# A change to a kernel

A Trainium2 kernel in raw Bass. Each change is traced through the code before it is run; then its result is given, and at the end why.

## The inputs

From the reference program:

~~~python
D_MODEL = 1024
BATCH = 1
SEQ = 512
DEPTH = 1
DEC_BATCH = 1
DEC_SEQ = 64
PAST_LEN = 256
CHUNK = 64
Q_BLOCK = 128
MLA_HEADS = 4
QK_NOPE = 128
QK_ROPE = 64
V_HEAD = 128
Q_LORA = 768
KV_LORA = 256
ROPE_BASE = 10000.0
GMLP_HEADS = 4
GMLP_HEAD_DIM = 128
GMLP_CHUNK = 128
MLA_WIDTH = MLA_HEADS * V_HEAD
GMLP_WIDTH = GMLP_HEADS * GMLP_HEAD_DIM
D_MIX = MLA_WIDTH + GMLP_WIDTH
D_IN = Q_LORA + KV_LORA + QK_ROPE + 2 * GMLP_WIDTH
PEER_HEADS = 8
N_KEYS = 128
N_EXPERTS = N_KEYS * N_KEYS
PEER_TOPK = 16
D_KEY = 256
PEER_BLOCK = 128
DEEPNORM_ALPHA = (2 * DEPTH) ** 0.25
DEEPNORM_BETA = (8 * DEPTH) ** -0.25
EPS = 1e-6
NEG = -1e30
kernel_name = 'hymba_mla_gmlp_peer_deepnorm_stream_step'
_drawn_inputs = setup_inputs
def setup_inputs(seed: int = 0) -> dict:
    key = jax.random.key(seed)
    ks = iter(jax.random.split(key, 40))
    def nrm(shape, s=1.0):
        return jax.random.normal(next(ks), shape, jnp.float32) * s
    L = DEPTH
    D = D_MODEL
    return {
        'x_prompt': nrm((BATCH, SEQ, D)),
        'x_sample': nrm((DEC_BATCH, DEC_SEQ, D)),
        'cache_ckv': nrm((L, DEC_BATCH, PAST_LEN, KV_LORA)),
        'cache_krope': nrm((L, DEC_BATCH, PAST_LEN, QK_ROPE)),
        'c_prompt': nrm((BATCH, D)),
        'c_sample': nrm((DEC_BATCH, D)),
        'ln_in_g': 1.0 + nrm((D,), 0.05),
        'ln_in_b': nrm((D,), 0.02),
        'w_ada': nrm((L, D, 6 * D), 0.2 * D ** -0.5),
        'b_ada': nrm((L, 6 * D), 0.01),
        'w_in': nrm((L, D, D_IN), D ** -0.5),
        'g_q': 1.0 + nrm((L, Q_LORA), 0.05),
        'g_kv': 1.0 + nrm((L, KV_LORA), 0.05),
        'w_uq': nrm((L, Q_LORA, MLA_HEADS * (QK_NOPE + QK_ROPE)), Q_LORA ** -0.5),
        'w_uk': nrm((L, KV_LORA, MLA_HEADS * QK_NOPE), KV_LORA ** -0.5),
        'w_uv': nrm((L, KV_LORA, MLA_HEADS * V_HEAD), DEEPNORM_BETA * KV_LORA ** -0.5),
        'g_v': 1.0 + nrm((L, GMLP_WIDTH), 0.05),
        'b_v': nrm((L, GMLP_WIDTH), 0.02),
        'w_s': nrm((L, GMLP_HEADS, GMLP_CHUNK, GMLP_CHUNK), 0.5 * GMLP_CHUNK ** -0.5),
        'b_s': 1.0 + nrm((L, GMLP_HEADS, GMLP_CHUNK), 0.01),
        'g_out_a': 1.0 + nrm((L, MLA_WIDTH), 0.05),
        'g_out_b': 1.0 + nrm((L, GMLP_WIDTH), 0.05),
        'w_o': nrm((L, D_MIX, D), DEEPNORM_BETA * D_MIX ** -0.5),
        'ln1_g': 1.0 + nrm((L, D), 0.05),
        'ln1_b': nrm((L, D), 0.02),
        'w_pq': nrm((L, D, PEER_HEADS * D_KEY), D ** -0.5),
        'sub_keys': nrm((L, PEER_HEADS, 2, N_KEYS, D_KEY // 2), (D_KEY // 2) ** -0.5),
        'peer_u': nrm((L, N_EXPERTS, D), D ** -0.5),
        'peer_v': nrm((L, N_EXPERTS, D), DEEPNORM_BETA),
        'ln2_g': 1.0 + nrm((L, D), 0.05),
        'ln2_b': nrm((L, D), 0.02),
    }
def setup_inputs(seed=0):
    import zlib
    import numpy as np
    out = dict(_drawn_inputs(seed))
    spreads = {}
    factors = {'b_v': 2.973, 'b_s': 3.676, 'ln2_b': 2.773}
    for name, (base, spread) in spreads.items():
        noise = np.random.default_rng([zlib.crc32(name.encode()), seed]).standard_normal(out[name].shape)
        drawn = base * np.exp(spread * noise) if base else spread * noise
        out[name] = __import__('jax').numpy.asarray(drawn.astype(out[name].dtype))
    for name, factor in factors.items():
        out[name] = (out[name] * factor).astype(out[name].dtype)
    return out
~~~

## The kernel

This version passes the check below. Parts that the changes do not touch are left out, as marked.

~~~python
from contextlib import ExitStack
import concourse.bass as bass
from concourse import mybir
F32 = mybir.dt.float32
F32R = mybir.dt.float32r
U32 = mybir.dt.uint32
ALU = mybir.AluOpType
ACT = mybir.ActivationFunctionType
AX = mybir.AxisListType
P = 128
D = 1024
KD = D // P
SEQ, DEC, PAST = 512, 64, 256
T = SEQ + DEC
H = T // 2
# ... lines 16 to 20 left out
HEADS, NOPE, ROPE, VH = 4, 128, 64, 128
# ... lines 22 to 27 left out
PH, NK, TOPK = 8, 128, 16
HP = 2 * PH
# ... lines 30 to 40 left out
C_ID, C_PERM, C_COS, C_SIN, C_IOTA = 0, P, 2 * P, 2 * P + T, 2 * P + 2 * T
# ... lines 42 to 49 left out
GS = 64
NG = ND // GS
GROUP = 4
NB = NK
NGR = NB // GROUP
PER = 2 * SLOTS // NGR
GB = 4
RING = 4
ORDER = dict(ada=48, w_in=Z_N, w_uq=6, w_o=KD, w_pq=HP)
RING_AT, SPLIT_AT = {}, {}
_g = 0
for _name, _n in ORDER.items():
    RING_AT[_name] = _g
    SPLIT_AT[_name] = _g - ORDER["ada"]
    _g += _n
WIDTH = dict(ada=KD, w_in=KD, w_uq=QK, w_o=KD, w_pq=KD)
def wait(eng, sem, value):
    if not (isinstance(value, int) and value <= 0):
        eng.wait_ge(sem, value)
# ... lines 69 to 81 left out
class Step:
    def __init__(self, at, i=None, by=0):
        self.at, self.i, self.by = at, i, by
    def __call__(self, times=1, plus=0):
        at = self.at * times + plus
        if self.i is None:
            return at
        assert at >= 0
        return self.i * (self.by * times) + at if at else self.i * (self.by * times)
class Chain:
    def __init__(self, eng, sem):
        self.eng, self.sem, self.n = eng, sem, 0
    def __call__(self, ins):
        ins.then_inc(self.sem, 1)
        self.n += 1
        self.eng.wait_ge(self.sem, self.n)
def build(nc, a):
    with ExitStack() as ctx:
        def sem(name):
            return ctx.enter_context(nc.semaphore(name))
        base = 16512
        def at(name, shape, offset, dt=F32):
            return nc.alloc_sbuf_tensor_at(name, shape, dt, offset=base + offset)
# ... lines 105 to 113 left out
        assert base + o <= 229344, base + o
        R = regions
# ... lines 116 to 131 left out
        w_raw = at("w_raw", [P, RING, D], R["wraw"])
        w_hi = at("w_hi", [P, 2, D], R["wsplit"], F32R)
        w_lo = at("w_lo", [P, 2, D], R["wsplit"] + 8192, F32R)
        z = at("z", [P, Z_N, T], R["z"])
        x_tok = at("x_tok", [P, NT, D], R["z"])
# ... lines 137 to 154 left out
        B = R["z"]
        skT = at("skT_sb", [P, HP, NK], B)
        q_blk = at("q_blk", [P, 2, T], B + 8192)
        found = at("found", [P, 2, NPT, TOPK], B + 12800)
        found_i = at("found_i", [P, 2, NPT, TOPK], B + 13440, U32)
        scratch = at("scratch", [P, NK], B + 14080)
        piece = at("piece", [P, 2, NK, GS], B)
        hit = at("hit", [P, SLOTS, TOPK], B + 65536)
        o = B + 73728
# ... lines 164 to 180 left out
        expo = small("expo", [P, SLOTS])
        ssum = small("ssum", [P, 16])
        chosen = small("chosen", [P, 3, SLOTS])
        assert o <= B + 81920
# ... lines 185 to 196 stand in the diff
        ga_hi = at("ga_hi", [P, 2, GROUP, ND], B + 32768, F32R)
        ga_lo = at("ga_lo", [P, 2, GROUP, ND], B + 32768 + 2 * GA, F32R)
        gath = at("gath", [P, GB, D], B + 32768 + 4 * GA)
        assert 32768 + 4 * GA + GB * 4096 <= 86016
        h2_tok = at("h2_tok", [P, D], B + 86016)
        f_tok = at("f_tok", [P, D], B + 90112)
        g_in = at("g_in", [P, 2, NG, 2, GS], B + 94208)
        a_g = at("a_g", [P, 2, ND], B + 101376)
        ga32 = at("ga32", [P, 2, ND], B + 104960)
        act_v = at("act_v", [P, SLOTS], B + 108544)
# ... lines 207 to 212 stand in the diff
        perm = consts[:, C_PERM:C_PERM + P]
        cosT = consts[:, C_COS:C_COS + T]
        sinT = consts[:, C_SIN:C_SIN + T]
        iota = consts[:, C_IOTA:C_IOTA + NK]
        def vec(name, k):
            return vecs[:, VEC_AT[name] + k:VEC_AT[name] + k + 1]
        ps = ctx.enter_context(nc.psum_tensor("ps", [P, 8, 512], F32))
        s_const, s_vec, s_cache, s_ukv, s_gm, s_sk, s_gb = map(sem, "s_const s_vec s_cache s_ukv s_gm s_sk s_gb".split())
        s_x = [sem(f"x_landed{i}") for i in range(NT)]
        s_w = [sem(f"w_landed{i}") for i in range(RING)]
        s_dve, s_act = sem("own_dve"), sem("own_act")
        names = """ones silu adaused ada var std xn xT x0e mod h32 hhi hlo whi wlo wused evac
# ... lines 225 to 231 stand in the diff
        s_g = [sem(f"rows_landed{i}") for i in range(GB)]
        s_u = [sem(f"u_landed{i}") for i in range(2)]
        s_v = [sem(f"v_landed{i}") for i in range(2)]
        s_gi = [sem(f"gates_landed{i}") for i in range(2)]
        s_gw = [sem(f"gates_written{i}") for i in range(2)]
        gates = nc.dram_tensor("dense_gates", (NG, P, NK, GS), F32, kind="Internal").ap()
        block = ctx.enter_context(nc.Block())
        N_LIN = ORDER["w_in"] + ORDER["w_uq"] + ORDER["w_o"] + ORDER["w_pq"]
        END = {n: SPLIT_AT[n] + ORDER[n] for n in ORDER}
        def each_step(eng, step):
            mid = NGR // 2
            def pairs(first, end, half):
                with eng.Fori(0, (end - first) // 2) as i:
                    step(Step(first, i, 2), 1, half)
                    step(Step(first + 1, i, 2), 0, half)
            step(Step(0), 0, 0, "first")
            step(Step(1), 1, 0)
            step(Step(2), 0, 0)
            pairs(3, mid - 1, 0)
            step(Step(mid - 1), 1, 0, "turn")
            step(Step(mid), 0, 1)
            pairs(mid + 1, NGR - 1, 1)
# ... lines 254 to 263 stand in the diff
                width = WIDTH[name] * P
                g0, s0 = RING_AT[name], SPLIT_AT[name]
                def load(b, u):
                    slot = (g0 + u) % RING
                    if name == "ada" or (isinstance(b, int) and g0 + b - RING < ORDER["ada"]):
                        wait(sp, s["adaused"], b + g0 - RING + 1)
                    else:
                        wait(sp, s["wlo"], b + s0 - RING + 1)
                    sp.dma_start(w_raw[:, slot, 0:width], dram[b]).then_inc(s_w[slot], 16)
                in_steps(sp, ORDER[name], RING, load)
            for name in ORDER:
                stream(name, a[name])
            for q in range(NG):
                sp.wait_ge(s["gst"], GS // 4 * (q + 1))
                sp.dma_start(gates[q], piece[:, q % 2]).then_inc(s_gw[q % 2], 16)
# ... lines 279 to 287 stand in the diff
                sp.dma_start(g_in[:, pair].rearrange("p s i t -> p s (i t)"), src).then_inc(s_gi[pair], 16)
            sp.wait_ge(s["wlo"], N_LIN)
            for b in range(2):
                load_u(Step(0), b, b)
            for i in range(2):
                sp.wait_ge(s_gw[i], 16 * len(range(i, NG, 2)))
            sp.wait_ge(s["sele"], NPT - 1)
# ... lines 295 to 310 stand in the diff
            sp.dma_start(gb2[:, 1], a["ln2_b"].partition_broadcast(P)).then_inc(s_gb, 16)
            for t, (t0, n) in enumerate(TILES):
                sp.wait_ge(s["y"], t + 1)
                dst = a["y_prompt"][t0:t0 + n] if t < SAMPLE else a["y_sample"]
                sp.dma_start(dst, y_tok[0:n, t % 2]).then_inc(s_y[t % 2], 16)
            for i in range(2):
                sp.wait_ge(s_y[i], 16 * len(TILES[i::2]))
            sp.wait_ge(s["out"], 16 * (1 + 2 * NT))
        @block.gpsimd
        def _(pool):
# ... lines 321 to 334 left out
            for t, (t0, n) in enumerate(TILES):
                pool.wait_ge(s["ote"], t + 1)
                dst_c, dst_k = (a["ckv_p"][t0:t0 + n], a["kr_p"][t0:t0 + n]) if t < SAMPLE else (a["ckv_s"], a["kr_s"])
                pool.dma_start(dst_c, o_tok[0:n, t, 0:KVL]).then_inc(s["out"], 16)
# ... lines 339 to 363 stand in the diff
            def pool_step(g, par, half, edge=None):
                if edge == "tail":
                    return
                table = a["peer_v"] if half else a["peer_u"]
                looped = g.i is not None
                for u in range(PER):
                    if u == 0:
                        pool.wait_ge(s["idx"], g(1, 1))
                        if looped:
                            pool.sem_inc(s["group"], 1)
                    if not (edge == "first" and u < GB):
                        pool.wait_ge(s["gd"], g(PER, u - GB + 1))
                        if looped:
                            pool.sem_inc(s["group"], 1)
                    pool.indirect_dma_start(out=gath[:, u % GB, :], out_offset=None, in_=table,
                                            in_offset=bass.IndirectOffsetOnAxis(ap=idx8[:, par, u:u + 1], axis=0)
# ... lines 380 to 382 left out
        def _(pe):
            def mm(out, lhsT, rhs, start, stop):
                return nc.tensor.matmul(out, lhsT, rhs, start=start, stop=stop)
# ... lines 386 to 396 left out
            def ada(b, u):
                pe.wait_ge(s_w[u], 16 * (b // RING) + 16 if isinstance(b, int) else (b - u) * (16 // RING) + 16)
                for k in range(KD):
                    ins = mm(ps[:, 0, 0:96].rearrange("p (f c) -> p f c", c=2)[:, b, :],
                             w_raw[:, u, k * P:(k + 1) * P], silu_c[:, k, :], k == 0, k == KD - 1)
                ins.then_inc(s["adaused"], 1)
            in_steps(pe, ORDER["ada"], RING, ada)
            def linear(name, behind=None):
                kk, s0 = WIDTH[name], SPLIT_AT[name]
                def one(b, u):
                    g = s0 + u
                    wait(pe, s["wlo"], b + s0 + 1)
                    wait(pe, s["evac"], b + s0 - 1)
                    for half, (c0, c1) in enumerate(HALVES):
                        n = 0
                        for k in range(kk):
                            for w, x in ((w_hi, act_hi), (w_hi, act_lo), (w_lo, act_hi)):
                                ins = mm(ps[:, 2 * (g % 2) + half, 0:H], w[:, g % 2, k * P:(k + 1) * P],
# ... lines 415 to 417 left out
                    if behind is not None and not (isinstance(b, int) and b == 0):
                        behind(b - 1, u - 1)
                in_steps(pe, ORDER[name], RING, one)
                if behind is not None:
                    behind(ORDER[name] - 1, ORDER[name] - 1)
            def column_sums(bank, src, blocks):
                for half, (c0, c1) in enumerate(HALVES):
                    for i, k in enumerate(blocks):
                        ins = mm(ps[:, bank + half, 0:H], ones[:], src[:, k, c0:c1], i == 0, i == len(blocks) - 1)
# ... lines 427 to 495 left out
            def scores(i):
# ... lines 497 to 502 left out
                mm(ps[0:n, i % 2, 0:nk], qT[:, h, t0:t0 + n], kT[:, h, k0:k0 + nk], True, False)
                mm(ps[0:n, i % 2, 0:nk], qT[r:r + ROPE, HEADS + h // 2, t0:t0 + n],
# ... lines 505 to 508 left out
            for i, (h, t) in enumerate(units):
# ... lines 510 to 523 left out
                for j, (k0, nk) in enumerate(kb):
                    ins = mm(ps[:, 4 + i % 2, 0:n], val[0:nk, k0 // P, h * VH:(h + 1) * VH],
# ... lines 526 to 549 left out
            ins.then_inc(s["h2t"], 1)
            pe.wait_ge(s["h2te"], 1)
            pe.wait_ge(s["h2lo"], 1)
            pe.wait_ge(s_sk, 16)
            def sub_scores(b, u):
                s0 = SPLIT_AT["w_pq"]
                pe.wait_ge(s["evac"], b + s0 + 1)
                wait(pe, s["top1"], b - 1)
                for t, (t0, n) in enumerate(PTILES):
                    ins = mm(ps[0:n, 4 + 2 * (u % 2) + t // 4, (t % 4) * NK:(t % 4 + 1) * NK],
                             q_blk[:, u % 2, t0:t0 + n], skT[:, b, :], True, True)
                ins.then_inc(s["smm"], 1)
            linear("w_pq", sub_scores)
            def transpose_choices(t):
                t0, n = PTILES[t]
                pe.wait_ge(s["chose"], t + 1)
                wait(pe, s["sele"], t)
                for c in range(3):
                    ins = nc.tensor.transpose(ps[:, 4, c * P:c * P + n], chosen[0:n, c, :], ident[0:n, 0:n])
                ins.then_inc(s["selt"], 1)
            pe.wait_ge(s["top1"], HP)
            transpose_choices(0)
# ... lines 572 to 585 stand in the diff
                (w1, w2), (x1, x2) = w, x
                mm(out, w1, x1, i == 0, False)
                mm(out, w1, x2, False, False)
                return mm(out, w2, x1, False, i == n - 1)
            def pe_step(g, par, half, edge=None):
                if edge != "tail":
                    for j in range(GROUP):
                        pe.wait_ge(s["ulo"], g(GROUP, j + 1))
                        wait(pe, s["ag"], g(GROUP, j - 1))
                        for k in range(KD):
                            c = slice(k * P, (k + 1) * P)
                            ins = three(ps[:, j % 2, 0:ND], (w_hi[:, j % 2, c], w_lo[:, j % 2, c]),
                                        (act_hi[:, k, 0:ND], act_lo[:, k, 0:ND]), k, KD)
                        ins.then_inc(s["amm"], 1)
# ... lines 600 to 607 stand in the diff
                        ins = three(ps[:, 2 + d % 4, 0:ND], (v_hi[:, e, c], v_lo[:, e, c]),
                                    (ga_hi[:, 1 - par, e], ga_lo[:, 1 - par, e]), e, GROUP)
                    ins.then_inc(s["fmm"], 1)
            each_step(pe, pe_step)
            pe.wait_ge(s["ag"], NB)
            pe.wait_ge(s["gd"], 2 * SLOTS)
# ... lines 614 to 616 left out
            pe.wait_ge(s["fe"], KD * NGR)
# ... lines 618 to 627 left out
        def _(act):
            step = Chain(act, s_act)
            def f(out, in_, func=ACT.Copy, **kw):
                return nc.scalar.activation(out, in_, func, **kw)
# ... lines 632 to 638 left out
            def linear(name, evacuate):
                kk, s0, g0 = WIDTH[name], SPLIT_AT[name], RING_AT[name]
                def loads(b, u):
                    first = (g0 + u) // RING + 1
                    return 16 * first if isinstance(b, int) and b < RING else (b - u) * (16 // RING) + 16 * first
                def one(b, u):
                    slot = (g0 + u) % RING
                    act.wait_ge(s_w[slot], loads(b, u))
                    wait(act, s["wused"], b + s0 - 1)
                    f(w_hi[:, (s0 + u) % 2, 0:kk * P], w_raw[:, slot, 0:kk * P]).then_inc(s["whi"], 1)
                    if evacuate is not None and not (isinstance(b, int) and b == 0):
                        out(b - 1, u - 1)
                def out(b, u):
                    act.wait_ge(s["wused"], b + s0 + 1)
                    pair = 2 * ((s0 + u) % 2)
                    to = q_blk[:, u % 2, :] if evacuate is q_blk else evacuate[:, b, :]
                    if evacuate is q_blk:
                        wait(act, s["smm"], b - 1)
                    f(to.rearrange("p (s h) -> p s h", s=2), ps[:, pair:pair + 2, 0:H]).then_inc(s["evac"], 1)
                in_steps(act, ORDER[name], RING, one)
                if evacuate is not None:
# ... lines 660 to 726 left out
            act.wait_ge(s["h2t"], 1)
            f(h2_tok[:], ps[:, 4:6, :].rearrange("p b n -> p (b n)")).then_inc(s["h2te"], 1)
            linear("w_pq", q_blk)
            def transposed(t):
                t0, n = PTILES[t]
                act.wait_ge(s["selt"], t + 1)
                f(sel[:, :, t0:t0 + n], ps[:, 4, 0:3 * P].rearrange("p (c n) -> p c n", c=3)[:, :, 0:n]).then_inc(s["sele"], 1)
            def exponentials(t):
                n = PTILES[t][1]
                act.wait_ge(s["fsub"], t + 1)
                f(expo[0:n], diff[0:n], ACT.Exp).then_inc(s["fexp"], 1)
            exponentials(0)
            transposed(0)
            exponentials(1)
# ... lines 741 to 750 stand in the diff
                    transposed(q // 2 + 1)
                if q % 2 == 1 and q // 2 + 2 < NPT:
                    exponentials(q // 2 + 2)
            def u_high(g, j):
                slot = j % 2
# ... lines 756 to 761 stand in the diff
                    i, pj = (j - 1) % GROUP, par if j else 1 - par
                    if behind:
                        act.wait_ge(s["amm"], g(GROUP, j))
                        wait(act, s["ga"], g(GROUP, j - 2))
# ... lines 766 to 779 stand in the diff
            act.wait_ge(s["wused"], N_LIN)
            u_high(Step(0), 0)
            for i in range(2):
                act.wait_ge(s_gw[i], 16 * len(range(i, NG, 2)))
# ... lines 784 to 788 left out
        def _(dve):
# ... lines 790 to 801 left out
            for t, (t0, n) in enumerate(TILES):
                v.tensor_scalar(x_tok[0:n, t], x_tok[0:n, t], meanvar[0:n, t, 0:1], rstd[0:n, t:t + 1],
                                ALU.subtract, ALU.mult).then_inc(s["xn"], 1)
# ... lines 805 to 812 left out
            b_ada = vecs[:, VEC_AT["b_ada"]:VEC_AT["b_ada"] + 48].unsqueeze(2).to_broadcast([P, 48, 2])
# ... lines 814 to 827 left out
            for k in range(KD):
                dve.wait_ge(s["hhi"], k + 1)
                v.tensor_tensor(act_lo[:, k], tmp[:, k], act_hi[:, k].bitcast(F32), ALU.subtract).then_inc(s["hlo"], 1)
            def linear(name, extra=None):
                kk, s0, g0 = WIDTH[name], SPLIT_AT[name], RING_AT[name]
                def one(b, u):
                    slot, g = (g0 + u) % RING, (s0 + u) % 2
                    dve.wait_ge(s["whi"], b + s0 + 1)
                    v.tensor_tensor(w_lo[:, g, 0:kk * P], w_raw[:, slot, 0:kk * P],
                                    w_hi[:, g, 0:kk * P].bitcast(F32), ALU.subtract).then_inc(s["wlo"], 1)
                    if extra is not None and not (isinstance(b, int) and b == 0):
                        extra(b - 1, u - 1)
                in_steps(dve, ORDER[name], RING, one)
                if extra is not None:
# ... lines 842 to 852 left out
            for g in range(GH):
                step(v.tensor_tensor(z[:, Z_GV + g], z[:, Z_GV + g], rows[:, 2], ALU.subtract))
# ... lines 855 to 872 left out
            v.tensor_tensor(act_lo[:, 0:QK], tmp[:, 0:QK], act_hi[:, 0:QK].bitcast(F32), ALU.subtract).then_inc(s["cqlo"], 1)
# ... lines 874 to 947 left out
            v.tensor_tensor(act_lo[:], tmp[:], act_hi[:].bitcast(F32), ALU.subtract).then_inc(s["mlo"], 1)
            dve.wait_ge(s["ax"], 1)
            def residual(b, u):
                s0 = SPLIT_AT["w_o"]
                dve.wait_ge(s["wused"], b + s0 + 1)
                bank = 2 * ((s0 + u) % 2)
                for c0, c1, c in ((0, H, 0), (H, SEQ, 0), (SEQ, T, 1)):
                    half = c0 // H
                    ins = v.scalar_tensor_tensor(r_T[:, b, c0:c1], ps[:, bank + half, c0 - half * H:c1 - half * H],
# ... lines 957 to 961 left out
            step(v.tensor_scalar(row(0), pair(4), 1.0 / D, None, ALU.mult))
            row0 = rows[:, 0].unsqueeze(1).to_broadcast([P, KD, T])
            v.tensor_tensor(r_T[:], r_T[:], row0, ALU.subtract).then_inc(s["rc1"], 1)
            dve.wait_ge(s["var1"], 1)
            v.tensor_scalar(row(1), pair(6), 1.0 / D, EPS, ALU.mult, ALU.add).then_inc(s["varr"], 1)
# ... lines 967 to 975 left out
            v.tensor_tensor(act_lo[:], h2T[:], act_hi[:].bitcast(F32), ALU.subtract).then_inc(s["h2lo"], 1)
            step(v.tensor_scalar(x0T[:], x0T[:], ALPHA, None, ALU.mult))
            def top16(vals, idx, src, scr):
                step(v.max(vals[:, 0:8], src))
                v.max_index(idx[:, 0:8], vals[:, 0:8], src)
                step(v.match_replace(scr, vals[:, 0:8], src, -3.0e38))
                step(v.max(vals[:, 8:16], scr))
                v.max_index(idx[:, 8:16], vals[:, 8:16], scr)
            def sub_tops(b):
                dve.wait_ge(s["smm"], b + 1)
                par = b % 2
                for t, (t0, n) in enumerate(PTILES):
                    top16(found[0:n, par, t], found_i[0:n, par, t],
                          ps[0:n, 4 + 2 * par + t // 4, (t % 4) * NK:(t % 4 + 1) * NK], scratch[0:n])
                step(v.tensor_copy(top[:, :, b, :], found[:, par]))
# ... lines 991 to 1006 stand in the diff
            def choose(t):
                t0, n = PTILES[t]
                lists = top[0:n, t].rearrange("p (h q) a -> p h q a", q=2)
                ids = top_f[0:n, t].rearrange("p (h q) a -> p h q a", q=2)
                s1, s2 = lists[:, :, 0], lists[:, :, 1]
                for a0 in range(5):
                    out = cand[0:n, :, START[a0]:START[a0] + ROW[a0]]
                    v.tensor_tensor(out, s2[:, :, 0:ROW[a0]], s1[:, :, a0:a0 + 1].to_broadcast([n, PH, ROW[a0]]), ALU.add)
                for i in range(2):
                    v.tensor_tensor(cand[0:n, :, START[5] + i:START[8]:2], s1[:, :, 5:8],
                                    s2[:, :, i:i + 1].to_broadcast([n, PH, 3]), ALU.add)
                step(v.tensor_tensor(cand[0:n, :, START[8]:NCAND], s1[:, :, 8:16], s2[:, :, 0:1].to_broadcast([n, PH, 8]), ALU.add))
                for h in range(PH):
                    top16(fin[0:n, h], pos[0:n, h], cand[0:n, h], cand2[0:n, 0:NCAND])
                v.tensor_tensor(diff[0:n].rearrange("p (h k) -> p h k", h=PH), fin[0:n],
                                fin[0:n, :, 0:1].to_broadcast([n, PH, TOPK]), ALU.subtract).then_inc(s["fsub"], 1)
                steps = step_i[0:n]
                step(v.tensor_copy(steps[:, :, 0:1], ids[:, :, 0, 0:1]))
                step(v.tensor_tensor(steps[:, :, 1:], ids[:, :, 0, 1:], ids[:, :, 0, 0:TOPK - 1], ALU.subtract))
                step(v.scalar_tensor_tensor(steps, steps, 64.0, start_steps[0:n].unsqueeze(1).to_broadcast([n, PH, TOPK]),
# ... lines 1027 to 1029 left out
                step(v.tensor_tensor(hit[0:n], pos_f[0:n].unsqueeze(2).to_broadcast([n, SLOTS, TOPK]),
                                     starts[0:n].unsqueeze(1).to_broadcast([n, SLOTS, TOPK]), ALU.is_ge))
                step(v.tensor_tensor(h4, h4, steps.unsqueeze(2).to_broadcast([n, PH, TOPK, TOPK]), ALU.mult))
# ... lines 1033 to 1036 left out
                if t >= 1:
                    dve.wait_ge(s["selt"], t)
                step(v.tensor_copy(chosen[0:n, 0], num_u[0:n, 0]))
                step(v.tensor_copy(num_f[0:n], num_u[0:n, 1]))
                step(v.tensor_tensor(num_f[0:n], pos_f[0:n], num_f[0:n], ALU.subtract))
                step(v.tensor_tensor(hit[0:n], num_f[0:n].unsqueeze(2).to_broadcast([n, SLOTS, TOPK]),
                                     iota[0:n, 0:TOPK].unsqueeze(1).to_broadcast([n, SLOTS, TOPK]), ALU.is_equal))
                step(v.tensor_tensor(h4, h4, ids[:, :, 1].unsqueeze(2).to_broadcast([n, PH, TOPK, TOPK]), ALU.mult))
                step(v.tensor_reduce(chosen[0:n, 1], hit[0:n], AX.X, ALU.add))
                dve.wait_ge(s["fexp"], t + 1)
# ... lines 1047 to 1049 left out
                if t == NPT - 1:
                    step(v.scalar_tensor_tensor(pos_f[0:n], chosen[0:n, 0], float(NK), chosen[0:n, 1], ALU.mult, ALU.add))
                    v.tensor_copy(expert[:], pos_f[:])
                g3 = (gate_s[:] if t == NPT - 1 else chosen[0:n, 2]).rearrange("p (h k) -> p h k", h=PH)
                v.tensor_tensor(g3, e3, ssum[0:n, 0:PH].unsqueeze(2).to_broadcast([n, PH, TOPK]), ALU.mult).then_inc(s["chose"], 1)
                dve.wait_ge(s["chose"], t + 1)
            choose(0)
# ... lines 1057 to 1071 stand in the diff
            dve.wait_ge(s["gmat"], ND // 4)
            def u_low(g, j):
# ... lines 1074 to 1079 stand in the diff
                dve.wait_ge(s_g[u % GB], g(PER // GB * 16, u // GB * 16 + 16))
                if half == 0:
                    v.tensor_tensor_reduce(gath[:, u % GB], gath[:, u % GB], h2_tok[:], 1.0, 0.0, ALU.mult, ALU.add,
                                           act8[:, par, u:u + 1]).then_inc(s["gd"], 1)
                else:
                    dve.wait_ge(s["gd"], g(PER, u))
                    w = act_g[:].rearrange("p (g u) -> p g u", u=PER)[:, g(1, -(NGR // 2)), u:u + 1]
                    v.scalar_tensor_tensor(f_tok[:], gath[:, u % GB], w, f_tok[:], ALU.mult, ALU.add).then_inc(s["gd"], 1)
            def dve_step(g, par, half, edge=None):
                for j in range(GROUP):
                    behind = not (edge == "first" and j == 0) and not (edge == "tail" and j > 0)
                    i, pj = (j - 1) % GROUP, par if j else 1 - par
                    if edge != "tail" and not (edge == "last" and j == GROUP - 1):
                        u_low(g, j + 1)
                    if behind:
                        dve.wait_ge(s["ag"], g(GROUP, j))
                        dve.wait_ge(s_gi[i // 2], g(16, 16 if j else 0))
                        wait(dve, s["gahi"], g(GROUP, j - 2))
                        wait(dve, s["galo"], g(GROUP, j - 2))
# ... lines 1099 to 1120 stand in the diff
                    dve.wait_ge(s["gd"], g(PER, PER))
                    v.tensor_copy(act_v[:].rearrange("p (g u) -> p g u", u=PER)[:, g()], act8[:, par]).then_inc(s["dots"], 1)
# ... lines 1123 to 1134 stand in the diff
            dve.wait_ge(s["ft"], 1)
            for k in range(KD):
                for c0, c1, c in ((ND, SEQ, 0), (SEQ, T, 1)):
                    ins = v.scalar_tensor_tensor(x0T[:, k, c0:c1], ps[:, k // 4, (k % 4) * P + c0 - ND:(k % 4) * P + c1 - ND],
# ... lines 1139 to 1141 left out
            for t, (t0, n) in enumerate(TILES):
# ... lines 1143 to 1152 left out
                step(v.tensor_scalar(y_tok[0:n, t % 2], src.rearrange("p b n -> p (b n)"), meanvar[0:n, t, 0:1],
                                     rstd[0:n, t:t + 1], ALU.subtract, ALU.mult))
                step(v.tensor_tensor(y_tok[0:n, t % 2], y_tok[0:n, t % 2], gb2[0:n, 0], ALU.mult))
                v.tensor_tensor(y_tok[0:n, t % 2], y_tok[0:n, t % 2], gb2[0:n, 1], ALU.add).then_inc(s["y"], 1)
_OUTS = dict(y_prompt=(1, SEQ, D), y_sample=(1, DEC, D), ckv_p=(1, 1, SEQ, KVL), kr_p=(1, 1, SEQ, ROPE),
             ckv_s=(1, 1, DEC, KVL), kr_s=(1, 1, DEC, ROPE), new_v=(1, 1, DEC, GH * P))
def layout(x):
    import numpy as np
    def blocked(w):
        n = w.shape[1] // P
        return w.reshape(w.shape[0] // P, P, n, P).transpose(2, 1, 0, 3).reshape(n, P, w.shape[0])
    def columns(v):
        return v.reshape(-1, P).T
# ... lines 1166 to 1169 left out
    uq = x["w_uq"][0].reshape(QL, HEADS, NOPE + ROPE)
    w_uq = np.concatenate([uq[:, :, :NOPE].reshape(QL, -1), uq[:, :, NOPE:].reshape(QL, -1)], axis=1)
    c = np.stack([x["c_prompt"][0], x["c_sample"][0]])
    vecs = {k: columns(x[k].reshape(-1)) for k in VEC_LEN if k != "c"}
    vecs["c"] = c.reshape(2, KD, P).transpose(2, 1, 0).reshape(P, 2 * KD)
    krc = x["cache_krope"][0, 0].T
    half = ROPE // 2
    freq = np.power(np.float32(10000.0), -np.arange(half, dtype=np.float32) * np.float32(2.0 / ROPE)).astype(np.float32)
# ... lines 1178 to 1182 left out
    perm[np.arange(P) ^ half, np.arange(P)] = 1.0
    consts = np.concatenate([np.eye(P), perm, cos, sin, np.tile(np.arange(NK), (P, 1)),
                             np.tile(START, (P, 1)), np.tile(np.diff([0] + START), (P, 1))], axis=1).astype(np.float32)
    out = dict(
        x_prompt=x["x_prompt"][0], x_sample=x["x_sample"][0], consts=consts,
        vecs=np.concatenate([vecs[k] for k in VEC_LEN], axis=1),
        cacheT=x["cache_ckv"][0, 0].T.reshape(CK, P, PAST).transpose(1, 0, 2),
        krcacheT=np.concatenate([krc, krc], axis=0),
        ada=blocked(x["w_ada"][0]), w_in=blocked(w_in), w_uq=blocked(w_uq), w_o=blocked(x["w_o"][0]), w_pq=blocked(x["w_pq"][0]),
        w_uk=x["w_uk"][0].reshape(CK, P, -1).transpose(1, 0, 2), w_uv=x["w_uv"][0].reshape(CK, P, -1).transpose(1, 0, 2),
# ... lines 1193 to 1199 stand in the diff
    import concourse.bacc as bacc
    from concourse.bass_utils import run_bass_kernel_spmd
    nc = bacc.Bacc("TRN2", target_bir_lowering=False, num_devices=1)
    arrays = layout(inputs)
# ... lines 1204 to 1208 left out
    return tuple(r.results[0][k].reshape(shape) for k, shape in _OUTS.items())
~~~

## The check

Each version is built for the chip and then run in the instruction-level simulator with its race detector on. The run must end, and the outputs must be finite and agree with the reference within bounds. A version can fail by a data race, a semaphore race, a deadlock, NaN or inf, wrong values, a read of memory that it has not written, or a refusal by the build. The simulator fills memory that was never written with NaN and refuses most reads of bytes that still belong to an earlier tile.

## Change 1, to the kernel above

~~~diff
--- before.py
+++ after.py
@@ -185,12 +185,11 @@
         top = at("top", [P, NPT, HP, TOPK], B + 90112)
         top_f = at("top_f", [P, NPT, HP, TOPK], B + 95232)
         sel = at("sel", [P, 3, ND], B + 100352)
-        one_i = at("one_i", [P, 8, NK], B + 105728)
-        eight_i = at("eight_i", [P, 8], B + 114944)
-        one_j = at("one_j", [P, 8, NK], B + 109824)
+        one_i = at("one_i", [P, 2, 8, NK], B + 81920)
+        one_j = at("one_j", [P, 2, 8, NK], B + 105728)
         expert = at("expert", [P, SLOTS], B + 113920, U32)
         gate_s = at("gate_s", [P, SLOTS], B + 114432)
-        assert base + B + 114976 <= 229344
+        assert base + B + 114944 <= 229344
         v_hi = at("v_hi", [P, GROUP, D], B, F32R)
         v_lo = at("v_lo", [P, GROUP, D], B + 16384, F32R)
         GA = GROUP * ND * 4
@@ -207,6 +206,10 @@
         act_g = at("act_g", [P, SLOTS], B + 109056)
         idx8 = at("idx8", [P, 2, PER], B + 109568, U32)
         act8 = at("act8", [P, 2, PER], B + 109632)
+        def quarter(x, c):
+            return x[:, :, c * D // 4:(c + 1) * D // 4]
+        def raw_quarter(c):
+            return w_raw[:, 2 + c % 2].rearrange("p (e n) -> p e n", e=GROUP)
         y_tok = at("y_tok", [P, 2, D], B)
         gb2 = at("gb2", [P, 2, D], B + 8192)
         ident = consts[:, C_ID:C_ID + P]
@@ -225,7 +228,7 @@
             sqz rowsA cqrow gelu vmean vc2 vvar vvarr vn cqn cqhi cqlo ckvn krmm krr qmm qr kmm kev vmm vev
             vtt vte gmm bt sc mx ex pn pt pte pv pve rowsB rowr sqab mhi mlo m
             r1 mean1 meanr rc1 sq1 var1 varr h2 h2hi h2lo smm sev topk
-            h2t h2te gd idx act wgt fsub fexp top1 chose selt sele eight onei onej gmat gst
+            h2t h2te gd idx act wgt fsub fexp top1 chose selt sele onei eqj onej gmat gst
             uhi ulo vhi vlo amm ag ga gahi galo fmm fe dots var2 std2 wsm ax group facc ft fte r2 yt y out otr ote vot""".split()
         s = {n: sem("s_" + n) for n in names}
         s_y = [sem(f"y_written{i}") for i in range(2)]
@@ -254,10 +257,14 @@
             step(Step(NGR - 1), 1, 1, "last")
             step(Step(NGR), 0, 1, "tail")
         def each_eight(eng, q, body):
+            n = GS // 8
             if q == 0:
-                body(0)
-            with eng.Fori(1 if q == 0 else 0, GS // 8) as i:
-                body(i)
+                for u in range(2):
+                    body(Step(u), Step(u), u)
+            first = 2 if q == 0 else 0
+            with eng.Fori(0, (n - first) // 2) as i:
+                for u in range(2):
+                    body(Step(q * n + first + u, i, 2), Step(first + u, i, 2), u)
         @block.sync
         def _(sp):
             def stream(name, dram):
@@ -279,9 +286,9 @@
             def load_u(g, j, slot):
                 wait(sp, s["ulo"], g(GROUP, j - 1))
                 sp.dma_start(w_raw[:, slot], a["peer_uT"][g(GROUP, j)]).then_inc(s_u[slot], 16)
-            def load_v(g, j, slot):
-                wait(sp, s["vlo"], g(GROUP, j - 1))
-                sp.dma_start(w_raw[:, 2 + slot], a["peer_v3"][g(GROUP, j)]).then_inc(s_v[slot], 16)
+            def load_v(g, c):
+                wait(sp, s["vlo"], g(4, c - 1))
+                sp.dma_start(w_raw[:, 2 + c % 2], a["peer_vq"].rearrange("g c p n -> (g c) p n")[g(4, c)]).then_inc(s_v[c % 2], 16)
             def load_gates(g, pair):
                 wait(sp, s["ga"], g(GROUP, 2 * pair + 2 - GROUP))
                 src = gates.rearrange("s j (b i) t -> b j s (i t)", i=2)[g(2, pair)]
@@ -295,16 +302,22 @@
             sp.wait_ge(s["chose"], NPT)
             for pair in range(2):
                 load_gates(Step(0), pair)
+            load_v(Step(0), 0)
             def sp_step(g, par, half, edge=None):
+                if edge == "tail":
+                    return
                 for j in range(GROUP):
-                    if edge != "tail" and not (edge == "last" and j >= 2):
+                    if not (edge == "last" and j >= 2):
                         load_u(g, j + 2, j % 2)
-                    if edge != "first":
-                        load_v(g, j - GROUP, j % 2)
-                    if j == 1 and edge not in ("first", "tail"):
+                    if j == 0:
+                        load_v(g, 1)
+                    if j == 1 and edge != "first":
                         load_gates(g, 1)
-                    if j == 3 and edge not in ("last", "tail"):
+                    if j == 3 and edge != "last":
                         load_gates(Step(g.at + 1, g.i, g.by), 0)
+                for c in (2, 3, 4):
+                    if not (edge == "last" and c == 4):
+                        load_v(g, c)
             each_step(sp, sp_step)
             sp.wait_ge(s["fmm"], KD * NGR)
             sp.dma_start(gb2[:, 0], a["ln2_g"].partition_broadcast(P)).then_inc(s_gb, 16)
@@ -339,25 +352,19 @@
                 pool.dma_start(dst_k, o_tok[0:n, t, KVL:]).then_inc(s["out"], 16)
             pool.wait_ge(s["h2"], 1)
             pool.dma_start(skT[:], a["skT"]).then_inc(s_sk, 16)
+            for b in range(HP):
+                slot, g = (RING_AT["w_pq"] + b) % RING, (SPLIT_AT["w_pq"] + b) % 2
+                pool.wait_ge(s["whi"], SPLIT_AT["w_pq"] + b + 1)
+                nc.gpsimd.tensor_tensor(w_lo[:, g], w_raw[:, slot], w_hi[:, g].bitcast(F32), ALU.subtract).then_inc(s["wlo"], 1)
+            def eight_gates(g, k, w):
+                pool.wait_ge(s["eqj"], g(1, 1))
+                if g.i is not None:
+                    pool.sem_inc(s["group"], 1)
+                gate = sel[:, 2].rearrange("p (g u) -> p g u", u=8)[:, g()]
+                nc.gpsimd.tensor_tensor(one_j[:, w], one_j[:, w], gate.unsqueeze(2).to_broadcast([P, 8, NK]),
+                                        ALU.mult).then_inc(s["onej"], 1)
             for q in range(NG):
-                pool.wait_ge(s["sele"], q // 2 + 1)
-                def rows_of(i):
-                    first = isinstance(i, int)
-                    def waits(sem, value):
-                        wait(pool, sem, value)
-                        if not first:
-                            pool.sem_inc(s["group"], 1)
-                    waits(s["onei"], i * 2 + q * (GS // 4))
-                    nc.gpsimd.tensor_copy(eight_i[:], sel[:, 0, q * GS:(q + 1) * GS].rearrange(
-                        "p (g u) -> p g u", u=8)[:, i]).then_inc(s["eight"], 1)
-                    waits(s["eight"], i + (q * (GS // 8) + 1))
-                    for u in range(8):
-                        if u % 4 == 0:
-                            waits(s["gmat"], i * 2 + (q * (GS // 4) + u // 4 - 1))
-                        ins = nc.gpsimd.tensor_scalar(one_i[:, u], iota, eight_i[:, u:u + 1], None, ALU.is_equal)
-                        if u % 4 == 3:
-                            ins.then_inc(s["onei"], 1)
-                each_eight(pool, q, rows_of)
+                each_eight(pool, q, eight_gates)
             pool.wait_ge(s["chose"], NPT)
             for i in range(2):
                 pool.wait_ge(s_gw[i], 16 * len(range(i, NG, 2)))
@@ -572,14 +579,13 @@
             for q in range(NG):
                 if q % 2 == 0 and q // 2 + 1 < NPT - 1:
                     transpose_choices(q // 2 + 1)
-                def eight(i):
+                def eight(g, k, w):
+                    pe.wait_ge(s["onei"], g(1, 1))
+                    pe.wait_ge(s["onej"], g(1, 1))
                     for v in range(2):
-                        n = i * 2 + (q * (GS // 4) + v + 1)
-                        pe.wait_ge(s["onei"], n)
-                        pe.wait_ge(s["onej"], n)
-                        wait(pe, s["gst"], i * 2 + (q * (GS // 4) + v - 1))
-                        for u in range(4):
-                            ins = mm(ps[:, 6 + v, u * NK:(u + 1) * NK], one_j[:, 4 * v + u], one_i[:, 4 * v + u], True, True)
+                        wait(pe, s["gst"], g(2, v - 1))
+                        for u in range(4 * v, 4 * v + 4):
+                            ins = mm(ps[:, 6 + v, (u % 4) * NK:(u % 4 + 1) * NK], one_j[:, w, u], one_i[:, w, u], True, True)
                         ins.then_inc(s["gmat"], 1)
                 each_eight(pe, q, eight)
             def three(out, w, x, i, n):
@@ -600,8 +606,9 @@
                 if edge == "first":
                     return
                 pe.wait_ge(s["galo"], g(GROUP))
-                pe.wait_ge(s["vlo"], g(GROUP))
                 for d in range(KD):
+                    if d % 2 == 0:
+                        pe.wait_ge(s["vlo"], g(4, d // 2 + 1 - 4))
                     wait(pe, s["fe"], g(KD, d - 3 - KD))
                     c = slice(d * P, (d + 1) * P)
                     for e in range(GROUP):
@@ -741,10 +748,10 @@
             for q in range(NG):
                 if q >= 2:
                     act.wait_ge(s_gw[q % 2], 16 * (q // 2))
-                def eight(i):
+                def eight(g, k, w):
                     for v in range(2):
-                        act.wait_ge(s["gmat"], i * 2 + (q * (GS // 4) + v + 1))
-                        to = piece[:, q % 2].rearrange("p i (g v t) -> p g v t i", v=2, t=4)[:, i, v]
+                        act.wait_ge(s["gmat"], g(2, v + 1))
+                        to = piece[:, q % 2].rearrange("p i (g v t) -> p g v t i", v=2, t=4)[:, k(), v]
                         f(to, ps[:, 6 + v, :].rearrange("p (t i) -> p t i", t=4)).then_inc(s["gst"], 1)
                 each_eight(act, q, eight)
                 if q % 2 == 0 and q // 2 + 1 < NPT - 1:
@@ -756,6 +763,10 @@
                 act.wait_ge(s_u[slot], g(8 * GROUP, (j - slot) * 8 + 16))
                 wait(act, s["amm"], g(GROUP, j - 1))
                 f(w_hi[:, slot], w_raw[:, slot]).then_inc(s["uhi"], 1)
+            def v_high(g, c):
+                act.wait_ge(s_v[c % 2], g(32, c // 2 * 16 + 16))
+                wait(act, s["fmm"], g(KD, 2 * c + 2 - KD))
+                f(quarter(v_hi, c), raw_quarter(c)).then_inc(s["vhi"], 1)
             def act_step(g, par, half, edge=None):
                 for j in range(GROUP):
                     behind = not (edge == "first" and j == 0) and not (edge == "tail" and j > 0)
@@ -766,14 +777,14 @@
                         f(a_g[:, i % 2], ps[:, i % 2, 0:ND], ACT.Gelu_apprx_tanh).then_inc(s["ag"], 1)
                     if edge != "tail" and not (edge == "last" and j == GROUP - 1):
                         u_high(g, j + 1)
-                    if edge != "first":
-                        act.wait_ge(s_v[j % 2], g(8 * GROUP, (j - j % 2 - GROUP) * 8 + 16))
-                        if j == 0:
-                            wait(act, s["fmm"], g(KD, -KD))
-                        f(v_hi[:, j], w_raw[:, 2 + j % 2]).then_inc(s["vhi"], 1)
+                    if edge != "first" and j == 0:
+                        v_high(Step(g.at - 1, g.i, g.by), 3)
                     if behind:
                         act.wait_ge(s["ga"], g(GROUP, j))
                         f(ga_hi[:, pj, i], ga32[:, i % 2]).then_inc(s["gahi"], 1)
+                if edge != "tail":
+                    for c in range(3):
+                        v_high(g, c)
                 if edge == "turn":
                     act.wait_ge(s["act"], 1)
                     f(act_g[:], act_v[:], ACT.Gelu_apprx_tanh).then_inc(s["wgt"], 1)
@@ -991,16 +1002,8 @@
                 v.tensor_copy(top_f[:, :, b, :], found_i[:, par]).then_inc(s["top1"], 1)
             step(v.memset(found[:], 0.0))
             step(v.memset(found_i[:].bitcast(F32), 0.0))
-            s0, g0 = SPLIT_AT["w_pq"], RING_AT["w_pq"]
-            def low(b):
-                slot, g = (g0 + b) % RING, (s0 + b) % 2
-                dve.wait_ge(s["whi"], b + s0 + 1)
-                v.tensor_tensor(w_lo[:, g], w_raw[:, slot], w_hi[:, g].bitcast(F32), ALU.subtract).then_inc(s["wlo"], 1)
-            for b in range(HP + 2):
-                if b < HP:
-                    low(b)
-                if b >= 2:
-                    sub_tops(b - 2)
+            for b in range(HP):
+                sub_tops(b)
             dve.wait_ge(s["top1"], HP)
             starts = consts[:, C_START:C_START + TOPK]
             start_steps = consts[:, C_START + TOPK:C_START + 2 * TOPK]
@@ -1057,15 +1060,12 @@
             choose(1)
             for q in range(NG):
                 dve.wait_ge(s["sele"], q // 2 + 1)
-                def rows_of(i):
-                    cols = sel[:, :, q * GS:(q + 1) * GS].rearrange("p c (g u) -> p c g u", u=8)
-                    for u in range(8):
-                        if u % 4 == 0:
-                            wait(dve, s["gmat"], i * 2 + (q * (GS // 4) + u // 4 - 1))
-                        ins = v.tensor_scalar(one_j[:, u], iota, cols[:, 1, i, u:u + 1], cols[:, 2, i, u:u + 1],
-                                              ALU.is_equal, ALU.mult)
-                        if u % 4 == 3:
-                            ins.then_inc(s["onej"], 1)
+                def rows_of(g, k, w):
+                    wait(dve, s["gmat"], g(2, -2))
+                    for c, rows8, done in ((1, one_j, "eqj"), (0, one_i, "onei")):
+                        number = sel[:, c].rearrange("p (g u) -> p g u", u=8)[:, g()]
+                        v.tensor_tensor(rows8[:, w], iota.unsqueeze(1).to_broadcast([P, 8, NK]),
+                                        number.unsqueeze(2).to_broadcast([P, 8, NK]), ALU.is_equal).then_inc(s[done], 1)
                 each_eight(dve, q, rows_of)
                 if q % 2 == 1 and q // 2 + 2 < NPT:
                     choose(q // 2 + 2)
@@ -1074,6 +1074,10 @@
                 slot = j % 2
                 dve.wait_ge(s["uhi"], g(GROUP, j + 1))
                 v.tensor_tensor(w_lo[:, slot], w_raw[:, slot], w_hi[:, slot].bitcast(F32), ALU.subtract).then_inc(s["ulo"], 1)
+            def v_low(g, c):
+                dve.wait_ge(s["vhi"], g(4, c + 1))
+                v.tensor_tensor(quarter(v_lo, c), raw_quarter(c), quarter(v_hi, c).bitcast(F32),
+                                ALU.subtract).then_inc(s["vlo"], 1)
             def indices(group, par):
                 v.tensor_copy(idx8[:, par], expert[:].rearrange("p (g u) -> p g u", u=PER)[:, group]).then_inc(s["idx"], 1)
             def slot_op(g, par, half, u):
@@ -1099,22 +1103,25 @@
                         v.tensor_tensor(ga32[:, i % 2].rearrange("p (s t) -> p s t", s=NG),
                                         a_g[:, i % 2].rearrange("p (s t) -> p s t", s=NG),
                                         g_in[:, i // 2, :, i % 2, :], ALU.mult).then_inc(s["ga"], 1)
-                    if edge != "first":
-                        dve.wait_ge(s["vhi"], g(GROUP, j + 1 - GROUP))
-                        v.tensor_tensor(v_lo[:, j], w_raw[:, 2 + j % 2], v_hi[:, j].bitcast(F32), ALU.subtract).then_inc(s["vlo"], 1)
+                    if edge != "first" and j == 0:
+                        v_low(Step(g.at - 1, g.i, g.by), 3)
                     if behind:
                         dve.wait_ge(s["gahi"], g(GROUP, j))
                         v.tensor_tensor(ga_lo[:, pj, i], ga32[:, i % 2], ga_hi[:, pj, i].bitcast(F32), ALU.subtract).then_inc(s["galo"], 1)
-                    if edge != "tail":
-                        slot_op(g, par, half, j)
+                    if j == 1 and edge not in ("last", "tail"):
+                        indices(0 if edge == "turn" else g(1, 1) if half == 0 else g(1, 1 - NGR // 2), 1 - par)
+                    if edge != "tail" and j % 2:
+                        slot_op(g, par, half, j // 2)
                 for d in range(KD):
                     if edge != "first":
                         dve.wait_ge(s["fmm"], g(KD, d + 1 - KD))
                         wait(dve, s["fe"], g(KD, d + 1 - 2 * KD))
                         v.scalar_tensor_tensor(x0T[:, d, 0:ND], ps[:, 2 + d % 4, 0:ND], mod[:, GT2 + d, 0:1],
                                                x0T[:, d, 0:ND], ALU.mult, ALU.add).then_inc(s["fe"], 1)
-                    if edge != "tail" and d % 2 == 1:
-                        slot_op(g, par, half, GROUP + d // 2)
+                    if edge != "tail" and d % 2 == 0 and d >= 2:
+                        v_low(g, d // 2 - 1)
+                    if edge != "tail" and d in (0, 1, 3, 4, 5, 7):
+                        slot_op(g, par, half, 2 + (0, 1, 3, 4, 5, 7).index(d))
                 if edge == "tail":
                     return
                 if half == 0:
@@ -1123,12 +1130,9 @@
                 if edge == "turn":
                     dve.wait_ge(s["dots"], NGR // 2)
                     v.memset(f_tok[:], 0.0).then_inc(s["act"], 1)
-                    indices(0, 1 - par)
                     dve.wait_ge(s["wgt"], 1)
                     v.tensor_tensor(act_g[:], act_g[:], gate_s[:], ALU.mult).then_inc(s["act"], 1)
                     dve.wait_ge(s["act"], 2)
-                elif edge != "last":
-                    indices(g(1, 1) if half == 0 else g(1, 1 - NGR // 2), 1 - par)
             u_low(Step(0), 0)
             indices(0, 0)
             each_step(dve, dve_step)
@@ -1193,7 +1197,7 @@
         wsT=x["w_s"][0].transpose(2, 0, 1), b_s=x["b_s"][0].reshape(-1),
         skT=x["sub_keys"][0].transpose(3, 0, 1, 2).reshape(P, HP, NK),
         peer_uT=x["peer_u"][0].reshape(NB, P, KD, P).transpose(0, 3, 2, 1).reshape(NB, P, D),
-        peer_v3=x["peer_v"][0].reshape(NB, P, D),
+        peer_vq=x["peer_v"][0].reshape(NGR, GROUP, P, 4, D // 4).transpose(0, 3, 2, 1, 4).reshape(NGR, 4, P, D),
         peer_u=x["peer_u"][0], peer_v=x["peer_v"][0], ln2_g=x["ln2_g"][0], ln2_b=x["ln2_b"][0])
     return {k: np.ascontiguousarray(v) for k, v in out.items()}
 def kernel(**inputs):
~~~

### Trace

Step 1, the hunks in order.
- Buffers: `one_i` becomes `[P, 2, 8, NK]` at B+81920, `one_j` becomes `[P, 2, 8, NK]` at B+105728; `eight_i` goes; the assert drops to 114944.
- Helpers `quarter` and `raw_quarter` view `v_hi`/`v_lo` and `w_raw[:, 2 + c % 2]`.
- Semaphore `eight` goes, `eqj` comes.
- `each_eight` passes Step objects g, k and a buffer index w.
- SP: `load_v` takes column quarters from `peer_vq`, with waits on `vlo`.
- Pool: takes the `w_pq` low halves (`w_lo`, `wlo`); multiplies `one_j` by the gate; no longer builds `one_i`.
- PE: `eight` uses both buffers and banks 6 and 7; pe_step waits on `vlo` by quarter.
- ACT: `eight` is indexed by g and k; `v_high` works by quarter.
- DVE: the `w_pq` low halves leave; both one-hots are built by one `tensor_tensor` each; `v_low`, earlier `indices`, a new slot order.
- Host: `peer_vq`.

Step 2, sizes. `sel` runs from 100352 to 105728, 5376 bytes = 3·ND·4, so ND = 448 and NG = 7. `found` takes 640 bytes = 2·NPT·16·4, so NPT = 5. The assert `o <= B + 81920` bounds the small buffers. New `one_j`: 2·8·128·4 = 8192 bytes, 105728 to 113920, ending where `expert` starts. New `one_i`: 8192 bytes, 81920 to 90112, ending where `top` starts. Against top and the small buffers it fits.

Step 3, does anything else alive occupy 81920 to 90112? The unchanged line `h2_tok = at("h2_tok", [P, D], B + 86016)` occupies 86016 to 90112. `one_i[:, 0]` is 81920 to 86016, and `one_i[:, 1]` is 86016 to 90112: exactly `h2_tok`. The question is when `h2_tok` lives. ACT writes it at `f(h2_tok[:], ps[:, 4:6, :]...).then_inc(s["h2te"], 1)`, directly before `linear("w_pq", q_blk)`, so before any routing. Its read is in `slot_op` with half == 0: `v.tensor_tensor_reduce(gath[:, u % GB], gath[:, u % GB], h2_tok[:], ...)`, in each_step, after all routing. Between the two, `rows_of` with w = 1 writes `one_i[:, 1]` for eights 1, 3, ..., 55. Before the change `one_i` was at 105728 and no printed buffer of the routing touched 86016. No printed line after routing refills `h2_tok`; PE's only wait on its write is `pe.wait_ge(s["h2te"], 1)`, one count.

Step 4, would this appear as a race instead? ACT's write of `h2_tok` precedes its `sele` increment on the same FIFO queue, and `h2te` reaches PE, whose later transposes feed `selt`. DVE waits `sele` before writing `one_i`. PE reads `one_i[:, 1]` and increments `gmat`; DVE waits `dve.wait_ge(s["gmat"], ND // 4)` = 112 (7·8·2) before the expert phase. PE issued those matmuls only after `onei`, so DVE's own write had completed as well. Every pair is ordered. The bytes hold written 0.0 and 1.0, so the read is finite and not of unwritten memory.

Step 5, what follows in numbers. At step 0, u = 0, DVE reduces gathered rows of `peer_u` against the 8·128 one-hot entries of eight 55, laid along partition = slot, instead of token rows of h2. `act8` goes to `act_v`, through Gelu to `act_g`, times `gate_s`, and scales the `peer_v` rows into `f_tok`. `f_tok` serves the last 128 tokens (columns ND to T, 64 prompt and 64 sample), and enters `x0T[:, k, c0:c1]`. Those outputs get unrelated expert activations.

Step 6, `each_eight`. q = 0: Step(0) and Step(1), then Fori(0, 3) from 2; q ≥ 1: Fori(0, 4) from 8q. DVE `wait(dve, s["gmat"], g(2, -2))`: eight G needs eights to G−2 consumed, the last user of buffer G % 2. G = 2 asks 2, G = 55 asks 108. PE's `gst` value 2G+v−1 equals the previous evacuation count of bank 6+v. Pool's in-place multiply waits `eqj` ≥ G+1, and `sel` is covered through DVE's `sele` wait. Each core works on its own partitions, so the Trainium skill's GPSIMD warning, that consecutive Pool instructions do not synchronise the cores, does not bite. This closes.

Step 7, `w_lo` from Pool. Could Pool's `wlo` increments overtake DVE's? Pool waited `h2` ≥ 1, which follows all of w_o. The slot of `w_lo` is free because `whi` was given after `wused`. SP reuses the raw slot only behind `wlo`. All operands are SBUF, which GpSimd may touch. No objection.

Step 8, V quarters. `load_v(g, c)` waits vlo 4g+c−1: the previous user of slot c % 2. Step 0 needs no wait for c = 0, and SP had `wlo` ≥ N_LIN first. `v_high(g, c)` waits `s_v` at 32g + 16·(c//2) + 16, two loads per slot per group, and `fmm` 8g+2c−6, group g−1's columns 2c and 2c+1. PE at d waits vlo 4(g−1)+d//2+1. Middle trip g = 5: c = 3 of group 4 is split at j = 0 of step 5, giving vlo 20, which SP's c = 1 of group 5 and PE's d = 6 ask for. Last: c = 4 is skipped, and of the V splits the tail performs only `v_high(31, 3)` and `v_low(31, 3)`. Host transpose gives [NGR, 4, P, GROUP, 256], matching `raw_quarter`.

Step 9, cycles. SP blocked on `load_v(g, 1)` needs DVE's j = 0; its `u` and gate loads were issued in step g−1. SP's c = 2 needs `v_low(g, 0)` at d = 2, after fmm 3, which PE reaches without later V data of group g. No cycle.

Step 10, `indices` at j = 1 writes `idx8[:, 1 - par]`. Its readers, step g−1's gathers, were all consumed by DVE's `s_g` waits. One increment per step matches Pool's `idx` g+1. Slot order 0, 1 then 2 to 7 covers PER = 8.

Step 11, weighing. The synchronisation holds everywhere printed. The overlap of `one_i[:, 1]` with `h2_tok` is met on every schedule, ordered, and yields finite numbers. The forecast is wrong values in the rows of the last 128 tokens; a complaint by the simulator over the aliased bytes is the less likely form.

Verdict before the run: it gives wrong values (chance of passing: 4 in 100).

### Result

The version read memory that it had not written, or went out of bounds.

~~~text
RuntimeError: Attempt to read data for sbuf tensor h2_tok_119 (id: 76) accessed memory that's potentially conflicting with
  - one_i_110 (line 104, 
~~~

## Trying a fix

Step 3 found this overlap: `h2_tok_119` is `h2_tok`, and `one_i_110` is the doubled `one_i`, whose second half takes its bytes. The message, cut after line 104, is the refusal step 11 thought less likely. Both `one_i` buffers need 8192 bytes idle during routing; `w_raw` offers them.

~~~diff
--- before.py
+++ after.py
@@ -186,5 +186,5 @@
         top_f = at("top_f", [P, NPT, HP, TOPK], B + 95232)
         sel = at("sel", [P, 3, ND], B + 100352)
-        one_i = at("one_i", [P, 2, 8, NK], B + 81920)
+        one_i = w_raw[:, 0:2].rearrange("p w (u n) -> p w u n", u=8)
         one_j = at("one_j", [P, 2, 8, NK], B + 105728)
         expert = at("expert", [P, SLOTS], B + 113920, U32)
~~~

`h2_tok` keeps its bytes, and `one_i` stays doubled. Pool's last `w_raw` read reaches DVE through `wlo`, PE and `smm`; PE's last `one_i` read reaches SP through `gmat`, ACT and `gst`, before `load_u` refills slots 0 and 1. The risks are a left-out user of `w_raw` during routing and a fault in the expert phase, hidden because the run stopped at its first `h2_tok` read. The quarter counts recount correctly, so passing is likely. Chance of passing: 86 in 100.

The patched version passed the check.

The patched version passed in the simulator and was not run on a chip. The run bears out the cause, and the check found no second fault behind the refusal. The patch cures the overwrite: `one_i` leaves the bytes of `h2_tok` and keeps both buffers, and no order is added: in the printed code `load_u` already came after the last `gst` wait. That no left-out line uses `w_raw` during routing was a guess, which the pass supports.

## Why change 1 failed

The deciding rule is that the simulator refuses most reads of bytes which now belong to another tensor, this one included, however well ordered the accesses are. It comes from the stated check and the message; the overlap comes from the code. Before the change `one_i` stood at B+105728, clear of `h2_tok`.

A chip would be harmed: by the code it would take one-hot rows as token rows (not run).

The trace in hindsight. Steps 3 and 5 found the cause with the right bytes. Step 11 went wrong: "a complaint by the simulator over the aliased bytes is the less likely form", and so did the use made of step 4's "The bytes hold written 0.0 and 1.0, so the read is finite and not of unwritten memory". That assumed only NaN-filled memory counts. The printed check says the simulator "refuses most reads of bytes that still belong to an earlier tile", and the refusal came before any output could be compared. The certain overlap called for a refused read, not for wrong values.

The patched version's pass agrees with steps 6 to 10, which found no other fault.

To carry over. When a buffer at a fixed offset moves or doubles, compare its byte range with every buffer that is alive while it is in use, including ones declared later. If a later read goes to bytes last written through another tensor, expect this simulator to refuse the read before values are compared.
